# A change to a kernel

A Trainium2 kernel in Tile. Each change is traced through the code before it is run; then its result is given, and at the end why.

## The inputs

From the reference program:

~~~python
D_MODEL = 1024
BATCH = 1
SEQ = 512
DEPTH = 2
BLOCK_Q = 128
EPS = 1e-6
NEG_INF = -1e30
ROPE_THETA = 10000.0
MLA_HEADS = 8
MLA_Q_RANK = 256
MLA_KV_RANK = 128
MLA_NOPE = 64
MLA_ROPE = 32
MLA_QK = MLA_NOPE + MLA_ROPE
MLA_V = 64
SB_HEADS = 8
SB_DIM = 64
SB_WIDTH = SB_HEADS * SB_DIM
FOX_HEADS = 16
FOX_DIM = 64
FOX_WIDTH = FOX_HEADS * FOX_DIM
D_FF = ((8 * D_MODEL // 3 + 255) // 256) * 256
EVEN_IN = MLA_Q_RANK + MLA_KV_RANK + MLA_ROPE + 3 * SB_WIDTH
EVEN_OUT = MLA_HEADS * MLA_V + SB_WIDTH
ODD_IN = 3 * FOX_WIDTH + FOX_HEADS
ODD_OUT = FOX_WIDTH
DEPTH_2 = 1
N_MEM = 256
MLSTM_HEADS = 4
MLSTM_HEAD_DIM = D_MODEL // MLSTM_HEADS
MLSTM_DIM = MLSTM_HEADS * MLSTM_HEAD_DIM
MLSTM_CHUNK = 128
CONV_WIDTH = 4
SGU_GROUPS = 8
SGU_GROUP_DIM = D_MODEL // SGU_GROUPS
SGU_DIM = SGU_GROUPS * SGU_GROUP_DIM
SGU_CHUNK = 128
N_BRANCH = 2
IN_WIDTHS = (2 * MLSTM_DIM, MLSTM_DIM, MLSTM_DIM, MLSTM_HEADS, MLSTM_HEADS, SGU_DIM, SGU_DIM, N_BRANCH * D_MODEL)
def setup_inputs(seed=0):
    out = dict(first_inputs(seed))
    for name, value in second_inputs(seed + 1).items():
        if name != "x":
            out[name + "_2"] = value
    return out
def setup_inputs(seed=0):
    import zlib
    import numpy as np
    out = dict(_drawn_inputs(seed))
    spreads = {}
    factors = {'l0_mla_q_a_norm': 3.482,
     'l0_mla_q_norm': 2.677,
     'l0_mla_k_norm': 2.927,
     'norm_mix_g_2': 4.083,
     'b_gate_2': 8.0,
     'conv_b_2': 35.214,
     'mh_norm_g_2': 8.0,
     'sgu_norm_g_2': 5.923,
     'b_s_2': 5.2,
     'norm_x_g_2': 8.0,
     'norm_mem_g_2': 8.0,
     'norm_moe_g_2': 3.078,
     'b_rg_2': 29.988,
     'b_re_2': 19.912,
     'norm_f_g_2': 7.947}
    for name, (base, spread) in spreads.items():
        noise = np.random.default_rng([zlib.crc32(name.encode()), seed]).standard_normal(out[name].shape)
        drawn = base * np.exp(spread * noise) if base else spread * noise
        out[name] = __import__('jax').numpy.asarray(drawn.astype(out[name].dtype))
    for name, factor in factors.items():
        out[name] = (out[name] * factor).astype(out[name].dtype)
    return out
~~~

## The kernel

This version passes the check below. Parts that the changes do not touch are left out, as marked.

~~~python
from contextlib import ExitStack
import concourse.bass as bass
import concourse.tile as tile
from concourse import mybir
F32 = mybir.dt.float32
F32R = mybir.dt.float32r
BF = mybir.dt.bfloat16
I32 = mybir.dt.int32
U32 = mybir.dt.uint32
AF = mybir.ActivationFunctionType
ALU = mybir.AluOpType
AX = mybir.AxisListType
PSUM = bass.MemoryType.PSUM
D = 1024
# ... lines 15 to 28 left out
class K:
    def __init__(self, ctx, tc, a, o):
# ... lines 31 to 33 left out
        self.const = e(tc.tile_pool(name="const", bufs=1))
        self.rp = e(tc.tile_pool(name="rp", bufs=1))
        self.wstack = e(ExitStack())
        self.tmp = self.wstack.enter_context(tc.tile_pool(name="tmp", bufs=2))
        self.act = self.wstack.enter_context(tc.tile_pool(name="act", bufs=1))
        self.wp = self.wstack.enter_context(tc.tile_pool(name="wp", bufs=1))
        self.ps = e(tc.tile_pool(name="ps", bufs=4, space=PSUM))
        self.pt = e(tc.tile_pool(name="pt", bufs=2, space=PSUM))
        self.pa = e(tc.tile_pool(name="pa", bufs=2, space=PSUM))
# ... lines 43 to 47 left out
        nc.vector.tensor_scalar(self.ident[:], i[:], 0.0, None, op0=ALU.is_equal)
        self.identb = c.tile([128, 128], BF, name="identb")
        nc.vector.tensor_scalar(self.identb[:], i[:], 0.0, None, op0=ALU.is_equal)
        self.mask_q = c.tile([128, 128], BF, name="mask_q")
        nc.vector.tensor_scalar(self.mask_q[:], i[:], 0.0, -1e30, op0=ALU.is_gt, op1=ALU.mult)
        self.x = c.tile([128, 4, D], F32, name="x")
    def mark(self, name):
        pass
# ... lines 56 to 59 left out
    def mm(self):
        return self.ps.tile([128, 512], F32, name="mm", tag="mm")
    def tr(self):
        return self.pt.tile([128, 512], F32, name="tr", tag="tr")
    def wload(self, src, nk, C, raws=None):
        pieces = self.wpieces(src, nk, C, raws)
        p = next(pieces)
# ... lines 67 to 70 left out
    def wraw(self, src, k0, nk, C, eng=None):
        n = min(max(1, 2048 // C), nk - k0)
        raw = self.rp.tile([128, 2048], F32, name="raw", tag="raw", bufs=2)
        (eng or self.nc.sync).dma_start(raw[:, : n * C].rearrange("p (k c) -> p k c", c=C), src[:, k0:k0 + n, :])
        return raw
    def wpieces(self, src, nk, C, raws=None):
# ... lines 77 to 79 left out
        for k0 in range(0, nk, kb):
            n = min(kb, nk - k0)
            raw = raws.pop(0) if raws else self.wraw(src, k0, nk, C)
            for s0 in range(0, n, max(1, kb // 2)):
                m = min(max(1, kb // 2), n - s0)
                hi = self.wp.tile([128, 1024], F32R, name="whi", tag="whi", bufs=4)
                lo = self.wp.tile([128, 1024], F32R, name="wlo", tag="wlo", bufs=4)
                rr = raw[:, s0 * C:(s0 + m) * C]
                nc.scalar.copy(hi[:, : m * C], rr)
                nc.vector.tensor_tensor(out=lo[:, : m * C], in0=rr, in1=hi[:, : m * C].bitcast(F32), op=ALU.subtract)
                h3 = hi[:, : m * C].rearrange("p (k c) -> p k c", c=C)
                l3 = lo[:, : m * C].rearrange("p (k c) -> p k c", c=C)
                for kk in range(m):
                    out.append((k0 + s0 + kk, h3[:, kk], l3[:, kk]))
# ... lines 94 to 98 left out
        mt(ps, ahi, bhi, start=start, stop=False)
        mt(ps, ahi, blo, start=False, stop=False)
        mt(ps, alo, bhi, start=False, stop=stop)
    def ws(self, *args, **kw):
        for _ in self.ws_steps(*args, **kw):
            pass
    def ws_steps(self, src, nk, C, hT, evac, N=512):
        nj = C // 128
        ps = [None] * nj
        for piece in self.wload(src, nk, C):
            for j in range(nj):
                if piece[0][0] == 0:
                    ps[j] = self.mm()
                for k, hi, lo in piece:
                    bh, bl = hT(k)
                    self.mm3(ps[j][:, :N], hi[:, j * 128:(j + 1) * 128], lo[:, j * 128:(j + 1) * 128], bh, bl, k == 0, k == nk - 1)
                if piece[-1][0] == nk - 1:
                    evac(j, ps[j])
                yield
    def narrow(self, src, hT, evac):
        nc = self.nc
        raw = self.rp.tile([128, 2048], F32, name="raw", tag="raw", bufs=2)[:, :256].rearrange("p (k c) -> p k c", c=32)
        both = self.wp.tile([128, 1024], F32R, name="whi", tag="whi", bufs=4)[:, :512].rearrange("p (k c) -> p k c", c=64)
        nc.sync.dma_start(raw, src)
        nc.scalar.copy(both[:, :, :32], raw)
        nc.vector.tensor_tensor(out=both[:, :, 32:], in0=raw, in1=both[:, :, :32].bitcast(F32), op=ALU.subtract)
        ps = self.mm()
        for k in range(8):
            for n in range(2):
                nc.tensor.matmul(ps[:64, :], both[:, k, :], hT(k)[n], start=k + n == 0, stop=k + n == 8)
        part = self.tmp.tile([128, D], F32, name="xn", tag="xn")[:64, :512]
        nc.scalar.copy(part, ps[:64, :])
        sel = self.tmp.tile([64, 36], F32, name="sel_n", tag="sel_n", bufs=1)
        nc.vector.tensor_reduce(out=sel[:, :32], in_=self.ident[:64, :64].rearrange("p (j f) -> p f j", f=32), op=ALU.add, axis=AX.X)
        nc.vector.tensor_copy(sel[:, 32:], sel[:, 4:8])
        ps = self.mm()
        nc.tensor.matmul(ps[:36, :], sel[:], part, start=True, stop=True)
        evac(0, ps)
    def ts(self, *args, **kw):
        for _ in self.ts_steps(*args, **kw):
            pass
    def ts_steps(self, src, nk, C, hT, evac, nt=4, first=False, last=False, whole=False, fine=False, bank=None, raws=None):
        ps = [None] * nt
        n = -(-nk // 2)
# ... lines 143 to 149 left out
        pieces = self.wload(src, nk, C, raws)
        for size in sizes:
            group = [kk for _ in range(size) for kk in next(pieces)]
            for t in range(nt):
                if group[0][0] == 0:
                    ps[t] = (bank or self.mm)()
                for k, hi, lo in group:
                    ah, al = hT(k)
                    sl = slice(t * 128, (t + 1) * 128)
                    self.mm3(ps[t][:, :C], ah[:, sl], al[:, sl], hi, lo, k == 0, k == nk - 1)
                    if (whole or fine) and k % 2 and k != group[-1][0]:
                        yield
                if group[-1][0] == nk - 1:
                    evac(t, ps[t])
                yield
    def rstd(self, out, ss, n, act=False):
        nc = self.nc
        w = ss.shape[-1]
        P = ss.shape[0]
        v = self.tmp.tile([128, 8], F32, name="rs_v", tag="rs_v")[:P, :w]
        r = self.tmp.tile([128, 8], F32, name="rs_r", tag="rs_r")[:P, :w]
        q = self.tmp.tile([128, 8], F32, name="rs_q", tag="rs_q")[:P, :w]
        tt = nc.vector.tensor_tensor
        nc.vector.tensor_scalar(v, ss, 1.0 / n, EPS, op0=ALU.mult, op1=ALU.add)
# ... lines 174 to 184 left out
            nc.vector.tensor_scalar(q, q, -0.5, 1.5, op0=ALU.mult, op1=ALU.add)
            tt(out=out if act or i == 2 else r, in0=r, in1=q, op=ALU.mult)
    def bcast(self, src, n, name, pool=None, tag=None, eng=None, bufs=1):
        t = (pool or self.tmp).tile([128, n], F32, name=name, tag=tag or name, bufs=bufs)
        (eng or self.nc.gpsimd).dma_start(t[:], bass.AP(tensor=src.tensor, offset=src.offset, ap=[[0, 128], [1, n]]))
        return t
    def norm_tile(self, src, gb, n=D, act=True):
        nc = self.nc
        xn = self.tmp.tile([128, D], F32, name="xn", tag="xn")[:, :n]
        ss = self.tmp.tile([128, 1], F32, name="ss", tag="ss", bufs=4)
        nc.scalar.activation(xn, src, AF.Square, accum_out=ss[:])
        rs = self.tmp.tile([128, 1], F32, name="rs", tag="rs", bufs=4)
        self.rstd(rs[:], ss[:], n, act)
        nc.vector.scalar_tensor_tensor(xn, src, rs[:], gb, op0=ALU.mult, op1=ALU.mult)
        return xn
    def split_out(self, ps, hi, lo):
        self.nc.scalar.copy(hi, ps)
        self.nc.vector.tensor_tensor(out=lo, in0=ps, in1=hi.bitcast(F32), op=ALU.subtract)
    def to_T(self, src, nk, hi, lo, t):
        nc = self.nc
        for k0 in range(0, nk, 4):
            m = min(4, nk - k0)
            pt = self.tr()
            for k in range(m):
# ... lines 209 to 220 stand in the diff
        with self.tc.high_priority(offset=500):
            for t in range(4):
                xn[t] = self.norm_tile(self.x[:, t, :], gb[:])
                if not pinned:
                    self.to_T(xn[t], 8, hi, lo, t)
                elif t > 0:
                    self.to_T(xn[t - 1], 8, hi, lo, t - 1)
            if pinned:
                self.to_T(xn[3], 8, hi, lo, 3)
        self.nc = nc
        return lambda k: (hi[:, k], lo[:, k])
    def ffn(self, g, wgu, wdn):
        nc = self.nc
        gb = self.bcast(g, D, "gb")
        with self.tc.tile_pool(name="ff", bufs=1) as fp:
            def pair():
                return (fp.tile([128, 512], F32R, name="fhi", tag="fhi", bufs=13),
                        fp.tile([128, 512], F32R, name="flo", tag="flo", bufs=13))
            w0 = []
            for k0 in (0, 4):
                raw = self.rp.tile([128, 2048], F32, name="raw", tag="raw", bufs=2)
                nc.sync.dma_start(raw[:].rearrange("p (k c) -> p k c", c=512), wgu[0][:, k0:k0 + 4, :])
                for k in range(4):
# ... lines 244 to 250 stand in the diff
                    pg = {}
                    def evac(j, ps):
                        if j < 2:
                            sg = fp.tile([128, 512], F32, name="sg", tag="sg", bufs=3)
                            nc.scalar.activation(sg[:], ps[:], AF.Silu)
                            pg[j] = sg
                            return
                        sg = pg[j - 2]
                        hi, lo = pair()
                        nc.vector.tensor_tensor(out=sg[:], in0=sg[:], in1=ps[:], op=ALU.mult)
                        nc.scalar.copy(hi[:], sg[:])
                        nc.vector.tensor_tensor(out=lo[:], in0=sg[:], in1=hi[:].bitcast(F32), op=ALU.subtract)
                        hs.append((hi, lo))
                    if b == 0:
                        ps = [self.mm() for _ in range(4)]
                        for t in range(2):
                            sl = slice(t * 256, (t + 1) * 256)
                            for j in range(4):
                                js = slice(j * 128, (j + 1) * 128)
                                for k in range(8):
                                    bh, bl = hT(k)
                                    self.mm3(ps[j][:, sl], w0[k][0][:, js], w0[k][1][:, js], bh[:, sl], bl[:, sl], k == 0, k == 7)
                                if t == 1:
                                    evac(j, ps[j])
                    else:
                        self.ws(wgu[b], 8, 512, hT, evac)
                nk = 2 * (b1 - b0)
                for half in range(2):
# ... lines 279 to 281 left out
                    self.ts(wdn[half][:, 2 * b0:2 * b1, :], nk, 512, lambda k: (hs[k][0][:], hs[k][1][:]), evac2, last=b0 > 0 and half == 1)
    def copy(self, i, out, src, scale=None):
        if i % 2:
            if scale is None:
                self.nc.vector.tensor_copy(out, src)
            else:
                self.nc.vector.tensor_scalar(out, src, scale, None, op0=ALU.mult)
        else:
            if scale is None:
                self.nc.scalar.copy(out, src)
            else:
                self.nc.scalar.mul(out, src, scale)
    def attn_steps(self, pool, pairs):
        nc = self.nc
        po = {}
        def logits(s):
# ... lines 298 to 301 left out
            for h in range(2):
# ... lines 303 to 309 left out
                nc.scalar.activation(p[:, :n], ps[:, :n], AF.Exp, bias=nm[:], accum_out=l[:])
# ... lines 311 to 314 left out
        def turn(s, ps):
            i = s % 4
            out = []
            for h, p in enumerate(ps):
# ... lines 319 to 323 left out
                self.copy(i + h, pT[:, :n], pt[:, :n])
                out.append(pT)
            return out
        def values(s, pTs):
            v, ohi, olo = pairs[s // 4][3:]
            i = s % 4
            if i == 0:
                po[s // 4] = self.mm()
# ... lines 332 to 347 left out
    def sb_head(self, pool, q, k, v, po):
        nc = self.nc
        sps = {}
        for kb in (3, 2, 1, 0):
            n = 512 - kb * 128
            z = self.mm()
# ... lines 354 to 373 left out
            else:
                xn = self.tmp.tile([128, 2, 512], F32R, name="xn", tag="xn")
                sph, spl = xn[:, 0], xn[:, 1]
                nc.vector.tensor_copy(sph[:, :n], sp[:, :n])
                nc.vector.tensor_tensor(out=spl[:, :n], in0=sp[:, :n], in1=sph[:, :n].bitcast(F32), op=ALU.subtract)
# ... lines 379 to 412 left out
    def rope(self, pool, x, t, H):
        nc = self.nc
        g = nc.gpsimd
        c = self.cos[:, t:t + 1, :].to_broadcast([128, H, 16])
        s = self.sin[:, t:t + 1, :].to_broadcast([128, H, 16])
        r1, r2 = x[:, :, 64:80], x[:, :, 80:96]
        m = [pool.tile([128, H, 16], F32, name=f"rp{i}", tag=f"rp{i}", bufs=2) for i in range(4)]
# ... lines 420 to 423 left out
        g.tensor_tensor(out=r1, in0=m[0][:], in1=m[1][:], op=ALU.subtract)
        g.tensor_tensor(out=r2, in0=m[2][:], in1=m[3][:], op=ALU.add)
    def heads_T(self, src, H, w, dst, t, scale=None):
        nc = self.nc
        for h0 in range(0, H, 4):
# ... lines 429 to 432 left out
            self.copy(t, dst[:w, h0:h0 + m, t * 128:(t + 1) * 128], pt[:w, : m * 128].rearrange("p (h c) -> p h c", c=128), scale)
# ... lines 434 to 436 left out
    def even_(self):
        nc, a, tc = self.nc, self.a, self.tc
        ex = tc.tile_pool
# ... lines 440 to 445 left out
        for t in range(4):
            sync.dma_start(self.x[:, t, :], x3[:, t, :])
            if t == 0:
                gb = self.bcast(a["l0_attn_norm"], D, "gb", eng=sync)
# ... lines 450 to 452 left out
        hT = self.norm_T(gb, True)
# ... lines 454 to 465 left out
        with ex(name="e_act", bufs=1) as ea:
# ... lines 467 to 472 left out
            with ex(name="e_pre", bufs=1) as ep:
# ... lines 474 to 503 left out
                for g in range(2):
                    def ev_uq(t, ps):
                        x = ep.tile([128, 4, 96], F32, name="qtm", tag="qtm", bufs=4)
                        sc = ep.tile([128, 4, 96], F32, name="qsc", tag="qsc", bufs=2)
                        ss = ep.tile([128, 4], F32, name="ss4", tag="ss4", bufs=2)
# ... lines 509 to 518 left out
                    def ev_kv(t, ps):
                        x = ep.tile([128, 4, 96], F32, name="ktm", tag="qtm", bufs=4)
                        sc = ep.tile([128, 4, 96], F32, name="ksc", tag="qsc", bufs=2)
                        ss = ep.tile([128, 4], F32, name="ss4", tag="ss4", bufs=2)
# ... lines 523 to 552 left out
            with ex(name="e_at", bufs=1) as ep:
# ... lines 554 to 558 left out
                steps = self.attn_steps(ep, pairs)
                fill = rest
                for pr in range(4):
# ... lines 562 to 575 left out
                    for h in range(2):
                        hh = 2 * pr + h
# ... lines 578 to 586 left out
    def odd(self):
        nc, a, tc = self.nc, self.a, self.tc
        self.table("natural_log_exp_and_others")
        hT = self.norm_T(self.bcast(a["l1_attn_norm"], D, "gb"))
        with tc.tile_pool(name="o_act", bufs=1) as oa:
# ... lines 592 to 611 left out
            with tc.tile_pool(name="o_f", bufs=1) as of:
# ... lines 613 to 636 left out
            with tc.tile_pool(name="o_at", bufs=1) as ep:
                qk = {}
                def proj(b):
                    for n in "qk":
                        qk[n, b] = ep.tile([128, 4, 512], F32, name="f" + n, tag="f" + n, bufs=2)
                    def ev(t, ps):
                        x = tm[t % 2]
                        ss = ep.tile([128, 8], F32, name="ss8", tag="ss8", bufs=2)
# ... lines 645 to 649 left out
                        hs = slice(b * 4, b * 4 + 4)
# ... lines 651 to 683 left out
    def mixer(self):
        nc, a, tc = self.nc, self.a, self.tc
        g = nc.gpsimd
        tt = nc.vector.tensor_tensor
        stt = nc.vector.scalar_tensor_tensor
        self.table("natural_log_exp_and_others")
        hT = self.norm_T(self.bcast(a["m_norm_mix"], D, "gb"))
        with tc.tile_pool(name="m_act", bufs=1) as ma:
# ... lines 692 to 695 left out
            C = ma.tile([128, 4, 2, 257], F32, name="C", tag="C")
# ... lines 697 to 699 left out
            cb = ma.tile([128, 16], F32, name="cb")
# ... lines 701 to 711 left out
            with tc.tile_pool(name="m_if", bufs=1) as mi:
# ... lines 713 to 724 left out
                sel = mi.tile([4, 4], F32, name="sel")
# ... lines 726 to 773 left out
            with mw as mp:
                def conv(dst, blk):
                    def ev(j, ps):
                        T = blk * 4 + j
# ... lines 778 to 791 left out
                for c in range(4):
                    num = mp.tile([128, 4, 257], F32, name="num", tag="num", bufs=1)
                    ss = mp.tile([128, 4], F32, name="mss", tag="mss", bufs=2)
                    for h in range(4):
# ... lines 796 to 798 left out
                        E = mp.tile([128, 128], F32, name="E", tag="E", bufs=3)
# ... lines 800 to 829 left out
                    r = mp.tile([128, 4], F32, name="mr", tag="mr", bufs=2)
# ... lines 831 to 850 left out
                for blk in range(2):
# ... lines 852 to 854 left out
                    self.ts(a["m_w_sv"][blk], 8, 512, hT, ev_sv)
                self.mark("m.sgu")
                sgg = self.bcast(a["m_sgu_norm"], D, "gb")
                for t in range(4):
                    xs = vb[:, t, :]
                    sc = self.tmp.tile([128, D], F32, name="xn", tag="xn")
                    s1 = mp.tile([128, 1], F32, name="sgs", tag="sgs", bufs=2)
                    s2 = mp.tile([128, 1], F32, name="sgr", tag="sgr", bufs=2)
                    nc.scalar.activation(sc[:], xs, AF.Square, scale=0.5, accum_out=s1[:])
                    self.rstd(s2[:], s1[:], D)
                    nc.vector.tensor_scalar(s2[:], s2[:], 0.5, None, op0=ALU.mult)
                    stt(xs, xs, s2[:], sgg[:], op0=ALU.mult, op1=ALU.mult)
# ... lines 867 to 873 left out
                g.tensor_tensor(out=wsT[:], in0=wsT[:], in1=mk[:, None, :].to_broadcast([128, 8, 128]), op=ALU.mult)
# ... lines 875 to 879 left out
                self.mark("m.u")
                for blk in range(2):
# ... lines 882 to 887 left out
                    self.ts(a["m_w_u"][blk], 8, 512, hT, ev_u)
                def gate(w, dst, bias, after=None):
                    for blk in range(2):
                        if bias is not None:
                            gb = self.bcast(bias[blk * 512:(blk + 1) * 512], 512, *(("gb2", mp) if blk else ("gb",)))
                        def ev(t, ps):
# ... lines 894 to 896 left out
                            else:
                                tt(out=th[:], in0=ps[:], in1=gb[:], op=ALU.add)
                                nc.scalar.activation(th[:], th[:], AF.Tanh, scale=0.5)
                            d = dst(t)[:, blk * 512:(blk + 1) * 512]
                            stt(d, th[:], 1.0, d, op0=ALU.add, op1=ALU.mult)
                            if after:
                                after(blk, t)
                        self.ts(w[blk], 8, 512, hT, ev, last=after is not None)
                ya = lambda t: qT[:, t].rearrange("p a b -> p (a b)")
                self.mark("m.gates")
# ... lines 907 to 909 left out
                for blk, old in enumerate(("kT", "va")):
                    yT[blk] = ma.tile([128, 2, 4, 512], F32R, name=f"yT{blk}", tag=old)
# ... lines 912 to 916 left out
            self.cross_mem(ma.tile([128, 2, D], F32, name="mem", tag="C"))
            self.out_proj(a["m_w_out"], *[[yT[k // 4][:, i, k % 4] for k in range(8)] for i in range(2)])
    def cross_mem(self, mem):
# ... lines 920 to 922 left out
        xm = self.xstack.enter_context(self.tc.tile_pool(name="x_mem", bufs=1, side="right"))
# ... lines 924 to 926 left out
        gm = self.bcast(a["x_norm_mem"], D, "gb2", xm)
# ... lines 928 to 930 left out
    def cross(self, n1, n2, n3):
        nc, a, tc = self.nc, self.a, self.tc
        tt = nc.vector.tensor_tensor
        with tc.tile_pool(name="x_act", bufs=1) as xa:
            kT = xa.tile([128, 8, 256], F32, name="xkT")
            v = xa.tile([128, 2, D], F32, name="xv")
            qT = xa.tile([128, 8, 512], F32, name="xqT")
            mT = self.mT
            for b in range(2):
                self.ws(a["x_w_k"][b], 8, 512, mT, lambda j, ps: self.copy(j, kT[:, 4 * b + j, :], ps[:, :256]), N=256)
            for b in range(2):
                self.ts(a["x_w_v"][b], 8, 512, mT, lambda t, ps: self.copy(t, v[:, t, b * 512:(b + 1) * 512], ps[:]), nt=2)
            self.xstack.close()
            self.pieces, self.rings, self.next_piece = [], [], 0
            self.order = [(p, r) for p in range(16) for r in range(12)]
            self.total = n1 + n2 + n3
            self.n3 = n3 - 2
            self.ring(n1, "ring1", side="right")
            self.mark("x.q")
            hT = self.norm_T(self.bcast(a["x_norm_x"], D, "gb"))
            for b in range(2):
                self.ws(a["x_w_q"][b], 8, 512, hT, lambda j, ps: self.copy(j, qT[:, 4 * b + j, :], ps[:]))
            ohi, olo = self.new_T()
            self.mark("x.attn")
            def logits(s):
# ... lines 956 to 962 left out
                p = xa.tile([128, 256], F32, name="xp", tag="xp", bufs=5)
                l = xa.tile([128, 1], F32, name="xl", tag="xl", bufs=4)
                nc.scalar.activation(p[:], ps[:, :256], AF.Exp, bias=nm[:], scale=0.0625, accum_out=l[:])
# ... lines 966 to 968 left out
            def values(s, p):
                h, i = s // 4, s % 4
                if i == 0:
                    po[h] = [self.mm(), self.mm()]
# ... lines 973 to 975 left out
                pT = xa.tile([128, 256], F32, name="xpT", tag="xp", bufs=5)
                self.copy(i, pT[:], pt[:, :256])
# ... lines 978 to 989 left out
        self.ring(n2, "ring2", side="right")
        self.x_out = a["x_w_o"], [ohi[:, k] for k in range(8)], [olo[:, k] for k in range(8)]
    def piece(self):
# ... lines 993 to 1001 left out
        t = pool.tile([128, 2048], F32, name="raw", tag=tag, bufs=n)[:].rearrange("p (a b) -> p a b", a=2)
# ... lines 1003 to 1020 left out
    def ring(self, n, name, pool=None, **kw):
        self.rings.append((n, pool or self.ctx.enter_context(self.tc.tile_pool(name=name, bufs=1, **kw)), name if pool else "ring"))
        for i in range(n):
            self.piece()
    def moe(self, out):
        nc, a, tc = self.nc, self.a, self.tc
        g = nc.gpsimd
        tt = nc.vector.tensor_tensor
        stt = nc.vector.scalar_tensor_tensor
# ... lines 1030 to 1032 left out
        T, E = 64, 32
        ma = e(tc.tile_pool(name="moe_a", bufs=1, side="right"))
        code = ma.tile([128, 4, E], F32, name="code")
# ... lines 1036 to 1042 left out
        gc = ma.tile([128, 8], F32, name="gc")
        io = ma.tile([128, 128], F32, name="io")
        rowi = ma.tile([128, 1], F32, name="rowi")
        g.iota(rowi[:], pattern=[[0, 1]], base=0, channel_multiplier=1, allow_small_or_imprecise_dtypes=True)
        slot = ma.tile([128, 4, E], F32, name="slot")
        ones = ma.tile([128, 128], F32, name="ones")
        g.memset(ones[:], 1.0)
        fc = ma.tile([128, 8], F32, name="f_gain_c")
        nc.gpsimd.dma_start(fc[:], a["norm_f_c"])
        g.iota(io[:], pattern=[[1, 128]], base=1, channel_multiplier=0, allow_small_or_imprecise_dtypes=True)
        nc.gpsimd.dma_start(gc[:], a["e_norm_c"])
        pe = Pinned(nc.tensor, tc)
        def gather(sel, early=()):
            xe = []
            def rows(ps, k0, ts_, flat=False):
                for k in range(2):
                    ks = slice((k0 + k) * 128, (k0 + k + 1) * 128)
                    for t in ts_:
                        for i in range(2):
                            pe.matmul(ps[:, k * 256:(k + 1) * 256], hs[t][i][:, ks], sel(t), start=t + i == 0 and not (flat and k), stop=t + i == 4, skip_group_check=flat)
            first = [self.at() for _ in early[:2]]
            for ts_ in early:
                for k0, ps in zip((0, 2), first):
                    rows(ps, k0, ts_, True)
                yield xe
# ... lines 1068 to 1074 stand in the diff
                xe.append(xp.tile([128, 2, 256], F32, name="xe", tag="xe", bufs=4))
                for k in range(2):
                    o, col = ps[:, k * 256:(k + 1) * 256], gc[:, k0 + k:k0 + k + 1]
                    if k0 % 4:
                        ts(xe[-1][:, k, :], o, col, None, op0=ALU.mult)
                    else:
                        nc.scalar.mul(xe[-1][:, k, :], o, col)
                yield xe
        with tc.tile_pool(name="moe_r", bufs=1, side="right") as mr:
            def T_(shape, name, dt=F32):
                return mr.tile(shape, dt, name=name)
            bias = self.bcast(a["e_b"], 36, "e_bias", mr)
            wr = T_([128, 8, 36], "wr")
            nc.gpsimd.dma_start(wr[:], a["e_w_r"])
            pair, part = T_([128, 36], "pair"), T_([128, 128], "part")
            tt(out=pair[:], in0=self.ident[:, :36], in1=self.ident[:, T:T + 36], op=ALU.add)
            g.memset(part[:], 0.0)
            L = T_([128, 4, 36], "L")
            rs = T_([128, 4], "rs")
            sb = T_([128, 128], "strict_b", BF)
            ob = T_([128, 128], "ones_b", BF)
            nc.vector.tensor_scalar(sb[:], self.jp[:], 0.0, None, op0=ALU.is_gt)
            g.memset(ob[:], 1.0)
# ... lines 1098 to 1104 stand in the diff
                ss = mr.tile([128, 1], F32, name="ss", tag="ss", bufs=4)
                hT = mr.tile([128, 8, 128], F32, name="rhT", tag="rhT", bufs=2)
                for k0 in (0, 4):
                    pt = self.tr()
# ... lines 1109 to 1115 stand in the diff
                for k in range(8):
                    nc.tensor.matmul(ps[k % 2 * T:k % 2 * T + 36, :128], wr[:, k, :], hT[:, k, :], start=k < 2, stop=k > 5)
                for i, p in enumerate((slice(0, 36), slice(T, T + 36))):
                    self.copy(i, part[p, :], ps[p, :128])
                yield
                nc.tensor.matmul(ps[:, 128:164], part[:], pair[:], start=True, stop=True)
                stt(L[:, t, :], ps[:, 128:164], rs[:, t:t + 1], bias[:], op0=ALU.mult, op1=ALU.add)
            self.mark("out_proj")
            for _ in self.out_steps(*self.x_out, 0, 0, 8):
                pass
            ways = [route(t) for t in range(4)]
# ... lines 1127 to 1151 stand in the diff
                red(out=m[:, r], in_=v, op=ALU.max, axis=AX.X)
                for t in range(r.start, r.stop):
                    stt(q[:, t], v[:, t - r.start], m[:, t:t + 1], desc[:, :n], op0=ALU.is_equal, op1=ALU.mult)
                red(out=j[:, r], in_=q[:, r], op=ALU.max, axis=AX.X)
                tt(out=q[:, r], in0=desc[:, None, :n].to_broadcast([128, r.stop - r.start, n]), in1=bc(j[:, r], n), op=ALU.is_equal)
            gm, v1, v2, jx = (T_([128, 4], n) for n in ("gm", "v1", "v2", "jx"))
            og, pen = (T_([128, 4, 4], n) for n in ("og", "pen"))
            em, o1, o2, cnt = (T_([128, 4, E], n) for n in ("em", "o1", "o2", "cnt"))
            cb = T_([128, 4, E], "cnt_b", BF)
            def choose(r):
                first_max(L[:, r, 0:4], 4, r, gm, og, jx)
                ts(pen[:, r], og[:, r], 2e30, -1e30, op0=ALU.mult, op1=ALU.add)
                for t in range(r.start, r.stop):
                    tt(out=em[:, t].rearrange("p (g j) -> p g j", j=8), in0=L[:, t, 4:36].rearrange("p (g j) -> p g j", j=8), in1=pen[:, t, :, None].to_broadcast([128, 4, 8]), op=ALU.min)
                first_max(em[:, r], E, r, v1, o1, jx)
                stt(em[:, r], o1[:, r], -2e30, em[:, r], op0=ALU.mult, op1=ALU.add)
# ... lines 1168 to 1184 stand in the diff
            nc.scalar.activation(ex[:], ex[:], AF.Exp)
            red(out=pg[:], in_=ex[:], op=ALU.add, axis=AX.X)
            nc.vector.reciprocal(pg[:], pg[:])
            tt(out=e2[:], in0=v2[:], in1=v1[:], op=ALU.subtract)
            nc.scalar.activation(e2[:], e2[:], AF.Exp)
            ts(dn[:], e2[:], 1.0, None, op0=ALU.add)
            nc.vector.reciprocal(dn[:], dn[:])
            tt(out=dn[:], in0=dn[:], in1=pg[:], op=ALU.mult)
            tt(out=e2[:], in0=e2[:], in1=dn[:], op=ALU.mult)
            tt(out=dn[:], in0=dn[:], in1=rs[:], op=ALU.mult)
            tt(out=e2[:], in0=e2[:], in1=rs[:], op=ALU.mult)
            tt(out=o1[:], in0=o1[:], in1=bc(dn, E), op=ALU.mult)
            tt(out=o2[:], in0=o2[:], in1=bc(e2, E), op=ALU.mult)
            tt(out=gate[:, :, :, 0:2], in0=o1[:].rearrange("p t (a b) -> p t a b", b=2), in1=o2[:].rearrange("p t (a b) -> p t a b", b=2), op=ALU.add)
            nc.vector.tensor_copy(gate[:, :, :, 2], bc(rs, E // 2))
            pc = self.at()
            for u in range(4):
                nc.tensor.matmul(pc[:, :E], ob[:], cb[:, u, :], start=u == 0, stop=u == 3)
            nc.vector.tensor_copy(tot[:], pc[:, :E])
        self.table("silu_and_others")
        mp = e(tc.tile_pool(name="moe_w", bufs=1, side="right", reuse_waits="tile"))
        self.mp, self.xp = mp, xp
        def hidden(pg, pu, gs, r, n=1):
            sg = mp.tile([128, 512], F32, name="sg", tag="sgm", bufs=1)
            nc.scalar.activation(sg[:], pg[:], AF.Silu, scale=r)
            for c in range(n):
                sl = slice(c * 512 // n, (c + 1) * 512 // n)
                stt(sg[:, sl], sg[:, sl], gs, pu[:, sl], op0=ALU.mult, op1=ALU.mult)
            return sg
        def turn(sg, n=1):
            hT = mp.tile([128, 4, 128], F32, name="hT", tag="hT", bufs=1)
            flat = hT[:].rearrange("p f s -> p (f s)")
            for c in range(n):
                pt = self.mm()
                sl = slice(c * 512 // n, (c + 1) * 512 // n)
                for f in range(sl.start, sl.stop, 128):
                    pe.transpose(pt[:, f:f + 128], sg[:, f:f + 128], self.ident[:])
                nc.scalar.copy(flat[:, sl], pt[:, sl])
            return hT
        def scatter(sel, cols, n):
            pt = self.tr()
            for t in range(4):
                pe.transpose(pt[:, t * 128:(t + 1) * 128], sel(t).bitcast(F32), self.ident[:])
            sT = mp.tile([128, 512], F32R, name="sT", tag="sT", bufs=2)
            nc.scalar.copy(sT[:], pt[:])
            pc = self.tr()
            for t in range(4):
                pe.matmul(pc[:, :n], sel(t).bitcast(F32), cols(t), start=t == 0, stop=t == 3)
# ... lines 1233 to 1235 left out
        def split_y(i, py):
            y = [mp.tile([128, 512], F32R, name=f"y{n}{i}", tag=f"y{n}" if i == 0 else t, bufs=1) for n, t in (("h", "hT"), ("l", "sgm"))]
            self.split_out(py[:], y[0][:], y[1][:])
            return slice(i * 512, (i + 1) * 512), y[0][:], y[1][:]
        def quarters(y):
            sl, yh, yl = y
            return [(slice(sl.start + c, sl.start + c + 256), yh[:, c:c + 256], yl[:, c:c + 256]) for c in (0, 256)]
# ... lines 1243 to 1253 left out
        def block_rows(j):
# ... lines 1255 to 1259 left out
            o3 = oh[:, None, :E].to_broadcast([128, 4, E])
            tt(out=pr_[:], in0=code[:], in1=o3, op=ALU.mult)
            red(out=cj[:], in_=pr_[:], op=ALU.add, axis=AX.X)
            ts(cj[:], cj[:], oh[:, E:E + 1], None, op0=ALU.subtract)
# ... lines 1264 to 1267 left out
            sel = ma.tile([128, 4, 128], F32R, name="sel_j", tag="sel", bufs=1)
            tt(out=sel[:], in0=cj[:, :, None].to_broadcast([128, 4, 128]), in1=io[:, None, :].to_broadcast([128, 4, 128]), op=ALU.is_equal)
            xe = []
            for i in range(2):
                xs = mp.tile([128, 512], F32, name="xs_j", tag=("yh", "yl")[i], bufs=1)
                ps = self.at()
                sl = slice(i * 512, (i + 1) * 512)
                for t in range(4):
                    pe.matmul(ps[:], sel[:, t, :], hs[t][0][:, sl], start=t == 0, stop=False)
                    pe.matmul(ps[:], sel[:, t, :], hs[t][1][:, sl], start=False, stop=t == 3)
                self.copy(i, xs[:], ps[:])
# ... lines 1279 to 1281 left out
                k4 = slice(4 * i, 4 * i + 4)
                xe.append(xp.tile([128, 4, 128], F32, name="xe_j", tag="xe", bufs=4))
                tt(out=xe[i][:], in0=pt[:].rearrange("p (k s) -> p k s", s=128), in1=gc[:, k4, None].to_broadcast([128, 4, 128]), op=ALU.mult)
            return (xe,) + scatter(lambda t: sel[:, t, :], lambda t: gj[:, t, :], 2)
        def block(rows, weights):
            xe, sT, gs = rows
            pg, pu = self.mm(), self.mm()
            for k in range(0, 8, 2):
                w = weights(k // 2)
                for kk in range(2):
                    for o, c in ((pg, 0), (pu, 512)):
                        pe.matmul(o[:], xe[k // 4][:, k % 4 + kk, :], w[:, kk, c:c + 512], start=k + kk == 0, stop=k + kk == 7)
            sg = hidden(pg, pu, gs[:, 0:1], gs[:, 1:2])
            hT = turn(sg)
            ys = []
            for i in range(2):
                py = self.mm()
                w = weights(4 + i)[:].rearrange("p a (b c) -> p (a b) c", c=512)
                for f in range(4):
                    pe.matmul(py[:], hT[:, f, :], w[:, f], start=f == 0, stop=f == 3)
                ys.append(split_y(i, py))
            return sT, ys
        def split():
# ... lines 1305 to 1310 left out
            stt(few[:, 0], to2[:, :, 1], 64.0, few[:, 0], op0=ALU.is_gt, op1=ALU.mult)
# ... lines 1312 to 1315 left out
            ts(few[:, 1], rowi[:].to_broadcast([128, h]), 32.0, 1 / 32, op0=ALU.is_lt, op1=ALU.mult)
            tt(out=second[:], in0=few[:, 0], in1=few[:, 1], op=ALU.mult)
            stt(second[:], rowi[:].to_broadcast([128, h]), 64.0, second[:], op0=ALU.is_ge, op1=ALU.add)
            tt(out=w[:], in0=code[:], in1=cap[:, None, :].to_broadcast([128, 4, E]), op=ALU.is_le)
            tt(out=slot[:], in0=code[:], in1=w[:], op=ALU.mult)
            s1, s2 = (slot[:].rearrange("p t (a b) -> p t a b", b=2)[:, :, :, i] for i in range(2))
            w2 = w[:, :, :h]
            stt(w2, s1, 1.0, few[:, 0:1].to_broadcast([128, 4, h]), op0=ALU.is_ge, op1=ALU.mult)
# ... lines 1324 to 1328 left out
        def further():
            q = xp.tile([128, 16, E], F32, name="ov_q", tag="xe", bufs=4)[:]
            tmp = mp.tile([128, 5, E], F32, name="ov", tag="pr_j", bufs=1)[:]
            nb, cum, one, ej, bj, cj = tmp[:, 0], tmp[:, 1], tmp[:, 2], tmp[:, 3, :16], tmp[:, 3, 16:], tmp[:, 4, :16]
            g.memset(one, 1.0)
            tt(out=cum, in0=tot[:], in1=cap[:], op=ALU.subtract)
            ts(nb, cum, 0.0, None, op0=ALU.is_gt)
            for i in (1, 2, 3):
                stt(nb, cum, 128.0 * i, nb, op0=ALU.is_gt, op1=ALU.add)
            nc.vector.tensor_tensor_scan(cum, one, nb, 0.0, op0=ALU.mult, op1=ALU.add)
            j16 = io[:, :16, None].to_broadcast([128, 16, E])
            tt(out=q, in0=cum[:, None, :].to_broadcast([128, 16, E]), in1=j16, op=ALU.is_lt)
            red(out=ej, in_=q, op=ALU.add, axis=AX.X)
            ts(ej, ej, float(E - 1), 1.0, op0=ALU.min, op1=ALU.add)
            tt(out=ohb[:, :, :E], in0=io[:, None, :E].to_broadcast([128, 16, E]), in1=ej[:, :, None].to_broadcast([128, 16, E]), op=ALU.is_equal)
            tt(out=nb, in0=cum, in1=nb, op=ALU.subtract)
            tt(out=q, in0=ohb[:, :, :E], in1=nb[:, None, :].to_broadcast([128, 16, E]), op=ALU.mult)
            red(out=bj, in_=q, op=ALU.add, axis=AX.X)
            tt(out=q, in0=ohb[:, :, :E], in1=cap[:, None, :].to_broadcast([128, 16, E]), op=ALU.mult)
            red(out=cj, in_=q, op=ALU.add, axis=AX.X)
            tt(out=bj, in0=io[:, :16], in1=bj, op=ALU.subtract)
            stt(cj, bj, 128.0, cj, op0=ALU.mult, op1=ALU.add)
# ... lines 1351 to 1358 left out
        def quad(Q):
            sel = ma.tile([128, 4, 2, 128], F32R, name="sel", tag="sel", bufs=1)
            for t in range(4):
                for p in range(2):
                    c0 = 4 * Q + 2 * p
                    ts(sel[:, t, p], io[:], slot[:, t, c0:c0 + 1], None, op0=ALU.is_equal)
                    stt(sel[:, t, p], io[:], slot[:, t, c0 + 1:c0 + 2], sel[:, t, p].bitcast(F32), op0=ALU.is_equal, op1=ALU.add)
            return sel, gather(lambda t: sel[:, t].rearrange("p a s -> p (a s)"))
        def pair(P, sel):
            sT, gs = scatter(lambda t: sel[:, t, P % 2], lambda t: gate[:, t, P, :], 3)
            if P < 2:
                nc.vector.tensor_copy(gs[T:, 0:1], gs[T:, 1:2])
            else:
                ts(gs[:, 1:2], gs[:, 1:2], gs[:, 0:1], second[:, P:P + 1], op0=ALU.subtract, op1=ALU.mult)
                tt(out=gs[:, 0:1], in0=gs[:, 0:1], in1=gs[:, 1:2], op=ALU.add)
            return sT, gs
        def parts(P):
            if P < 2:
                return [(0, T, slice(0, 1)), (T, T, slice(1, 2))]
            x = nc.values_load(regs[0:1, 33 + P:34 + P], engines=[mybir.EngineType.PE], min_val=0, max_val=1)
            return [(0, 32, bass.ds(x, 1)), (32, 32, slice(0, 1)), (64, 64, slice(1, 2))]
        last = iter(())
        def over():
            ws = [self.place() for _ in range(2)]
            n_over = nc.values_load(regs[0:1, 0:1], min_val=0, max_val=15)
            with tc.For_i(0, n_over, 1) as j:
# ... lines 1385 to 1389 left out
                for _ in self.finish(combine(sT, quarters(ys[0]) + quarters(ys[1])), 0):
                    pass
        for P in range(16):
            Q, pr = P // 2, P % 2
            if P == 15:
                norm = self.final(out, pe, fc, ones)
                next(norm)
# ... lines 1397 to 1416 left out
            if pr and Q < 7:
                xe = next(steps)
            if not pr:
                cols = pair(P + 1, sel)
            hT = turn(sg, 1 + P // 15)
# ... lines 1422 to 1428 left out
            if not pr and Q < 7:
                sel, steps = quad(Q + 1)
# ... lines 1431 to 1448 left out
                    y = [xp.tile([128, 256], F32R, name=f"y{n}x", tag="xe", bufs=4)[:] for n in "hl"]
# ... lines 1450 to 1460 left out
    def place(self):
        n, pool, tag = self.rings[0]
        return pool.tile([128, 2, D], F32, name="ring", tag=tag, bufs=n)
    def final(self, out, pe, gain, ones):
        nc, mp = self.nc, self.mp
        self.o_ss = mp.tile([128, 4, 4], F32, name="fss")
        self.tmp = mp
        self.o_out = out[0].rearrange("(t p) d -> t p d", p=128)
        rows = [self.place(), self.place()]
        self.o_rows = [rows[t // 2][:, t % 2] for t in range(4)]
        nc.vector.tensor_scalar(gain[:], gain[:], -0.5, None, op0=ALU.mult)
        gb = self.place()
# ... lines 1473 to 1481 left out
    def finish(self, steps, i):
        nc, ss = self.nc, self.o_ss
        tt = nc.vector.tensor_tensor
# ... lines 1485 to 1513 left out
    def out_proj(self, w, hi, lo, done=(0, 0)):
# ... lines 1515 to 1613 left out
~~~

## The check

Each version is built for the chip and then run in the instruction-level simulator with its race detector on. The run must end, and the outputs must be finite and agree with the reference within bounds. A version can fail by a data race, a semaphore race, a deadlock, NaN or inf, wrong values, a read of memory that it has not written, or a refusal by the build. The simulator fills memory that was never written with NaN and refuses most reads of bytes that still belong to an earlier tile. Tile gives a tile its slot at its first write; tiles of one tag take their slots in the order in which the code first writes them, while other ready work may be reordered; a deadlock over slots is found when the kernel is built.

## Change 1, to the kernel above

~~~diff
--- before.py
+++ after.py
@@ -209,12 +209,12 @@
                 nc.tensor.transpose(pt[:, k * 128:(k + 1) * 128], src[:, (k0 + k) * 128:(k0 + k + 1) * 128], self.ident[:])
             p3 = pt[:, : m * 128].rearrange("p (k c) -> p k c", c=128)
             self.split_out(p3, hi[:, k0:k0 + m, t * 128:(t + 1) * 128], lo[:, k0:k0 + m, t * 128:(t + 1) * 128])
-    def new_T(self, nk=8, N=512):
-        hi = self.act.tile([128, nk, N], F32R, name="hThi", tag="hThi")
-        lo = self.act.tile([128, nk, N], F32R, name="hTlo", tag="hTlo")
+    def new_T(self, pool=None):
+        hi = (pool or self.act).tile([128, 8, 512], F32R, name="hThi", tag="hThi")
+        lo = (pool or self.act).tile([128, 8, 512], F32R, name="hTlo", tag="hTlo")
         return hi, lo
-    def norm_T(self, gb, pinned=False):
-        hi, lo = self.new_T()
+    def norm_T(self, gb, pinned=False, pool=None):
+        hi, lo = self.new_T(pool)
         nc, xn = self.nc, {}
         if pinned:
             self.nc = Engines(nc, scalar=Pinned(self.nc.scalar, self.tc))
@@ -244,7 +244,7 @@
                     hi, lo = pair()
                     self.split_out(raw[:, k * 512:(k + 1) * 512], hi[:], lo[:])
                     w0.append((hi, lo))
-            hT = self.norm_T(gb)
+            hT = self.norm_T(gb, pool=fp)
             for (b0, b1) in ((0, 6), (6, 11)):
                 hs = []
                 for b in range(b0, b1):
@@ -1068,7 +1068,7 @@
             for k0 in range(0, 8, 2):
                 if first:
                     ps = first.pop(0)
-                    rows(ps, k0, (3,), True)
+                    rows(ps, k0, (2, 3), True)
                 else:
                     ps = self.at()
                     rows(ps, k0, range(4))
@@ -1098,7 +1098,7 @@
             desc = T_([128, E], "desc")
             ts(desc[:], io[:, :E], -1.0, E + 1.0, op0=ALU.mult, op1=ALU.add)
             tt(out=wr[:], in0=wr[:], in1=gc[:, :, None].to_broadcast([128, 8, 36]), op=ALU.mult)
-            self.tmp = mr
+            old, self.tmp = self.tmp, mr
             sel = ma.tile([128, 4, 2, 128], F32R, name="sel", tag="sel", bufs=1)
             def route(t):
                 xt = self.x[:, t, :]
@@ -1109,7 +1109,7 @@
                     for k in range(4):
                         nc.tensor.transpose(pt[:, k * 128:(k + 1) * 128], xt[:, (k0 + k) * 128:(k0 + k + 1) * 128], self.ident[:])
                     self.copy(k0 // 4 if t < 2 else 0, hT[:, k0:k0 + 4, :], pt[:].rearrange("p (k c) -> p k c", c=128))
-                nc.scalar.activation(sel[:].rearrange("p t a s -> p (t a s)"), xt, AF.Square, accum_out=ss[:])
+                nc.scalar.activation(old.tile([128, D], F32, name="xn", tag="xn")[:], xt, AF.Square, accum_out=ss[:])
                 self.rstd(rs[:, t:t + 1], ss[:], D, True)
                 yield
                 ps = self.at()
@@ -1127,25 +1127,6 @@
             for i, _ in enumerate(self.out_steps(*self.x_out, 1, 0, 8, last=True, fine=True)):
                 if 6 < i < 13:
                     next(ways[(i - 7) // 3], None)
-            self.mark("router")
-            for t in range(4):
-                if t < 3:
-                    next(ways[t + 1], None)
-                for _ in ways[t]:
-                    pass
-            for way in ways:
-                for _ in way:
-                    pass
-            self.ring(2, "raw", self.rp)
-            self.wstack.close()
-            hx = e(tc.tile_pool(name="moe_h", bufs=1, reuse_waits="tile"))
-            xp = e(tc.tile_pool(name="moe_x", bufs=1, reuse_waits="tile"))
-            hs = [[hx.tile([128, D], F32R, name=f"h{n}{t}") for n in "hl"] for t in range(4)]
-            for t in range(4):
-                xt, (hh, hl) = self.x[:, t, :], hs[t]
-                self.copy(t < 2, hh[:], xt)
-                (nc.vector if t == 1 else g).tensor_tensor(out=hl[:], in0=xt, in1=hh[:].bitcast(F32), op=ALU.subtract)
-            self.ring(self.n3, "ring3")
             def bc(t, n):
                 return t[:, :, None].to_broadcast([128, t.shape[1], n])
             def first_max(v, n, r, m, q, j):
@@ -1168,17 +1149,39 @@
                 first_max(em[:, r], E, r, v2, o2, jx)
                 tt(out=cb[:, r], in0=o1[:, r], in1=o2[:, r], op=ALU.add)
                 tt(out=cnt[:, r], in0=o1[:, r], in1=o2[:, r], op=ALU.add)
+            def place(r):
+                choose(r)
+                pr = self.mm()
+                for t in range(r.start, r.stop):
+                    for u in range(t + 1):
+                        pe.matmul(pr[:, t * E:(t + 1) * E], (sb if u == t else ob)[:], cb[:, u, :], start=u == 0, stop=u == t)
+                stt(code[:, r], pr[:, r.start * E:r.stop * E].rearrange("p (t e) -> p t e", e=E), 1.0, cnt[:, r], op0=ALU.add, op1=ALU.mult)
+                for t in range(r.start, r.stop):
+                    tt(out=sel[:, t].rearrange("p a (b s) -> p (a b) s", s=T), in0=code[:, t, :4][:, :, None].to_broadcast([128, 4, T]), in1=io[:, None, :T].to_broadcast([128, 4, T]), op=ALU.is_equal)
+            self.mark("router")
+            for t in range(4):
+                if t < 3:
+                    next(ways[t + 1], None)
+                for _ in ways[t]:
+                    pass
+                if t == 1:
+                    with tc.high_priority(offset=200):
+                        place(slice(0, 2))
+            self.ring(2, "raw", self.rp)
+            self.wstack.close()
+            hx = e(tc.tile_pool(name="moe_h", bufs=1, reuse_waits="tile"))
+            xp = e(tc.tile_pool(name="moe_x", bufs=1, reuse_waits="tile"))
+            hs = [[hx.tile([128, D], F32R, name=f"h{n}{t}") for n in "hl"] for t in range(4)]
+            for t in range(4):
+                xt, (hh, hl) = self.x[:, t, :], hs[t]
+                self.copy(t < 2, hh[:], xt)
+                (nc.vector if t == 1 else g).tensor_tensor(out=hl[:], in0=xt, in1=hh[:].bitcast(F32), op=ALU.subtract)
+            self.ring(self.n3, "ring3")
             with tc.high_priority(offset=200):
-                steps = gather(lambda t: sel[:, t].rearrange("p a s -> p (a s)"), ((0, 1), (2,)))
-                for r in (slice(0, 2), slice(2, 3), slice(3, 4)):
-                    choose(r)
-                    pr = self.mm()
-                    for t in range(r.start, r.stop):
-                        for u in range(t + 1):
-                            pe.matmul(pr[:, t * E:(t + 1) * E], (sb if u == t else ob)[:], cb[:, u, :], start=u == 0, stop=u == t)
-                    stt(code[:, r], pr[:, r.start * E:r.stop * E].rearrange("p (t e) -> p t e", e=E), 1.0, cnt[:, r], op0=ALU.add, op1=ALU.mult)
-                    for t in range(r.start, r.stop):
-                        tt(out=sel[:, t].rearrange("p a (b s) -> p (a b) s", s=T), in0=code[:, t, :4][:, :, None].to_broadcast([128, 4, T]), in1=io[:, None, :T].to_broadcast([128, 4, T]), op=ALU.is_equal)
+                steps = gather(lambda t: sel[:, t].rearrange("p a s -> p (a s)"), ((0, 1),))
+                xe = next(steps)
+                for r in (slice(2, 4),):
+                    place(r)
                     xe = next(steps)
             ex, pg, e2, dn = pen, gm, jx, v1
             tt(out=ex[:], in0=L[:, :, 0:4], in1=bc(gm, 4), op=ALU.subtract)
~~~

### Trace

1. The diff, hunk by hunk.
 - `new_T` loses `nk`, `N` and gains `pool`; `norm_T` passes `pool` on. Tags `hThi`, `hTlo`, F32R [128,8,512], 16384 B each per partition.
 - `ffn` calls `self.norm_T(gb, pool=fp)`, so these two tags enter pool `ff`.
 - `gather` finishes its early bank with `(2, 3)` instead of `(3,)`.
 - `old, self.tmp = self.tmp, mr`; the Square scratch in `route` moves from `sel` to `old`'s tag `xn`.
 - The router loop, the ring and the `hs` block move below `choose`; `place(r)` is new. It runs for `slice(0, 2)` inside the loop at t == 1 and for `slice(2, 4)` after `hs`. `early` becomes `((0, 1),)`. The second drain loop goes.

2. `new_T`: is any caller left with arguments? The printed ones are `norm_T` and `ohi, olo = self.new_T()` in `cross`; both fit. With no pool the shape is [128,8,512], as the old defaults gave. Other callers would be in lines left out, and nothing printed shows one with arguments.

3. `ffn` life time: is `hT` read after `ff` closes? Reads are `hT(k)` in the b == 0 branch and `self.ws(wgu[b], 8, 512, hT, evac)` for b = 1..10, both inside the `with`. Each tile is written by `to_T` for t = 0..3, k0 = 0 and 4, so all 8×512 columns are filled before the b == 0 matmuls. One allocation per tag and per `ff` pool means no slot wait inside it.

4. Space in `ff`: 13×2048 = 26624 for `fhi`, the same for `flo`, 3×2048 = 6144 for `sg`, plus 32768 new: 92160 B. Beside it `act` still holds 32768 for the other callers, `wp` 2×4×4096 = 32768, `rp` 16384. `tmp` shows `xn` 8192, `gb` 4096, and about 700 in small tiles (`sel_n` 160, `ss`, `rs`, the three `rs_*`). `const` shows `x` 16384, `ident` 512, `identb` 256, `mask_q` 256, with perhaps 1100 for the iota and whatever else the left-out lines put there. The sum is about 205,600 B. The Trainium skill's SBUF page gives about 208 KiB usable on trn2, 212,992 B. Some 7 KiB remains for unprinted tags. `x_mem` and the right-side rings are opened in later phases. The printed tiles fit; the total is not fully formed.

5. `old.tile([128, D], F32, name="xn", tag="xn")`: is that pool still open? `old` is what `self.tmp` held before `mr`, by the printed lines the `wstack` pool. Route first stages run in `out_steps` (i = 7, 8, 9 advance `ways[0]`; 10, 11, 12 advance `ways[1]`) and in the router loop. That loop drains `ways[0]`..`ways[3]`: t = 0 steps `ways[1]`, t = 1 steps `ways[2]`, t = 2 steps `ways[3]`, t = 3 drains it. `self.wstack.close()` comes after. So the removed second drain loop had nothing left to run. The tile is 4096 B like other `xn` tiles, with 2 slots. ScalarE writes it and nothing reads it; only `ss` is consumed, by `rstd`. The later `moe_h` memory waits on that write through the tile release.

6. Inputs of `place(slice(0, 2))`: are `L[:, 0]` and `L[:, 1]` written? Both ways are drained by t == 1, and the last stage of `route` does the `stt(L[:, t, :], ...)`. `desc`, `io`, `sb`, `ob` are set earlier; `gm` to `cb` are now made before the loop. `bc`, `first_max` and `choose` are defined above the call. `code` and `cb` are touched only at 0:2. High priority moves issue, but RAW dependences on `L` stay tracked.

7. `place(slice(2, 4))` by numbers. `first_max` indexes `v[:, t - r.start]`, i.e. 0 and 1 for t = 2, 3, with `m[:, t:t+1]` absolute; `em[:, r]` has width 2, so it matches. In `pr`, t = 2 takes u = 0, 1, 2 and t = 3 takes u = 0..3, with `cb[:, 0]` and `cb[:, 1]` left by the first call. Each start clears bits over the bank, but the t = 2 group has stopped before t = 3 starts, and the skill's PSUM page says only bits, not data, are cleared. The read is columns 64:128, all written.

8. `sel`: formerly the Square wrote the whole tile; does anything now read an unwritten part? `place` fills `sel[:, t]` as 4×64 = 256 elements for t = 0, 1, then 2, 3. The early gather reads `sel(0)`, `sel(1)`; `(2, 3)` are read after the second `place`. No uncovered read.

9. `gather` with one early group: `first` goes over `early[:2]`, which has one member, so one bank. `zip((0, 2), first)` yields only k0 = 0, so `rows(ps, 0, (0, 1), True)`. Start fires once, at k = 0, t = 0, i = 0; k = 1 finds clear bits and overwrites. The first loop trip pops that bank and adds t = 2 and 3; stop at t = 3, i = 1. All four t's enter exactly once. Is the open bank disturbed between? `place` uses `mm()`, the `ps` pool; the routes' `at()` uses are finished. k0 = 2 now takes its own bank with all four t's, then k0 = 4 and 6 wait for evacuations.

10. Generator count: before, three `next` calls ended after k0 = 0; now one `next` ends the early part and one after `place` ends k0 = 0. Three yields remain for the main loop in both. `hs` and `xp` are bound before the first `next`.

11. Deadlock: PE work through `pe` runs first `place`, early gather, second `place`, in code order. The early gather waits on `hs`, which waits on the `wstack` releases; those need `out_steps` and the routes, which use unpinned `nc.tensor` and never wait on the gather. The `mm` slots used by `place` follow `out_steps` ones, whose evacuations need nothing from `place`. No cycle appears. `Pinned` itself is left out.

12. Weighing: the riskiest new access is the Square into `old`'s `xn`, closed by the draining loop standing before `self.wstack.close()`; the early bank is closed by `rows(ps, k0, (2, 3), True)`. The residual doubt is the 32 KiB in `ff`, with about 7 KiB to spare, and unprinted `new_T` callers. The forecast is a pass, with a build refusal as the main alternative.

Verdict before the run: it passes the check (chance of passing: 82 in 100).

### Result

The version passed the check.

## Why change 1 passed

A near version produced NaN or inf:

~~~text
NonfiniteError: dt.float32@x_87_set:[[4096, 128], [1, 256]]_acted has 32678 nonfinite elements, 99.725341796875%
~~~

From that version to this one:

~~~diff
--- before.py
+++ after.py
@@ -1099,5 +1099,5 @@
             ts(desc[:], io[:, :E], -1.0, E + 1.0, op0=ALU.mult, op1=ALU.add)
             tt(out=wr[:], in0=wr[:], in1=gc[:, :, None].to_broadcast([128, 8, 36]), op=ALU.mult)
-            self.tmp = mr
+            old, self.tmp = self.tmp, mr
             sel = ma.tile([128, 4, 2, 128], F32R, name="sel", tag="sel", bufs=1)
             def route(t):
@@ -1110,5 +1110,5 @@
                         nc.tensor.transpose(pt[:, k * 128:(k + 1) * 128], xt[:, (k0 + k) * 128:(k0 + k + 1) * 128], self.ident[:])
                     self.copy(k0 // 4 if t < 2 else 0, hT[:, k0:k0 + 4, :], pt[:].rearrange("p (k c) -> p k c", c=128))
-                nc.scalar.activation(sel[:].rearrange("p t a s -> p (t a s)"), xt, AF.Square, accum_out=ss[:])
+                nc.scalar.activation(old.tile([128, D], F32, name="xn", tag="xn")[:], xt, AF.Square, accum_out=ss[:])
                 self.rstd(rs[:, t:t + 1], ss[:], D, True)
                 yield
~~~

The easiest place to break was the Square scratch in `route`. Only `accum_out=ss[:]` is wanted; the squares are thrown away. In the kernel before the change they landed in `sel`, and that was harmless there: all four ways were drained before any `tensor_tensor` with `op=ALU.is_equal` filled `sel[:, t]`.

This change calls `place(slice(0, 2))` at t == 1. `ways[2]` has run its first stage by then, through `next(ways[t + 1], None)`, but `ways[3]` starts only at t = 2. With the old line its Square over all of `sel` would follow, in program order, the one-hot rows just written to `sel[:, 0]` and `sel[:, 1]`. Tile keeps that write order, so the later early gather of tokens 0 and 1 would multiply by squares of `self.x[:, 3, :]`.

`old.tile([128, D], F32, name="xn", tag="xn")[:]` sends the squares elsewhere, and `self.wstack.close()` comes only after the drain.

The near version differs in just these lines and ended with 32678 nonfinite elements of the 32768 in a 128-by-256 access of `x_87`; its row step of 4096 fits `self.x`, [128, 4, D], and not an `xe` tile, whose row is 512 elements. Finite but wrong selectors explain corrupt gathered rows; the path from there to the nonfinite elements (overflow is a guess) is not shown by the message.

On a chip. No chip run of this version is shown, and a pass in the simulator leaves that open.

The trace in hindsight. The forecast was right. Step 5 shows the new scratch is legal, and step 8 asks about `sel`, but only "does anything now read an unwritten part?"; the overwrite of rows 0 and 1 by the Square of `ways[3]`, the risk the new line removes, is never stated. Step 11's "The early gather waits on `hs`, which waits on the `wstack` releases" stands on the pool order and holds as far as printed. Step 9: "k0 = 2 now takes its own bank with all four t's" is right. Step 4 rested on left-out tiles and a guess ("perhaps 1100"); step 2 on unseen callers; step 11 on the unprinted `Pinned`. The pass settles space and callers for the build.

To carry over. When part of a buffer's final fill is moved ahead of a loop that still uses the whole buffer as throw-away scratch, run the remaining trips by hand and check that every scratch write lands elsewhere or earlier.
